# A change to a kernel

A Trainium2 kernel in Tile for eight cores. Each change is traced through the code before it is run; then its result is given, and at the end why.

## The inputs

From the reference program:

~~~python
D_MODEL = 2048
BATCH = 1
SEQ = 128
DEPTH = 2
DEC_BATCH = 1
DEC_SEQ = 128
PAST_LEN = 128
GRID_W = 64
A_WIDTH = 1024
A_HEADS = 8
A_DK = A_WIDTH // A_HEADS
A_DV = A_WIDTH // A_HEADS
B_WIDTH = 1024
B_GROUPS = 4
B_CHUNK = 128
C_GROUPS = 4
SCAN_CHUNK = 64
D_FF = 5632
CONV_W = 3
N_HGRN_LAYERS = (DEPTH + 1) // 2
IN_WIDTH_0 = 5 * A_WIDTH + 2 * B_WIDTH
IN_SPLITS = (A_WIDTH, 2 * A_WIDTH, 3 * A_WIDTH, 4 * A_WIDTH, 5 * A_WIDTH, 5 * A_WIDTH + B_WIDTH)
EPS = 1e-6
kernel_name = 'hybrid_hgrn2_gmlp_fnet_convffn_diffusion_step'
_first_inputs = setup_float32
_narrow_inputs = setup_float32
~~~

The reference program's inputs, by name, type and shape, before any split over the cores:

~~~text
x_prompt: bfloat16 [1, 128, 2048]
x_sample: bfloat16 [1, 128, 2048]
state_l0_hgrn: bfloat16 [1, 2, 8, 128, 128]
c: bfloat16 [1, 2048]
c_ctx: bfloat16 [2048]
mod_w_0: bfloat16 [2048, 12288]
mod_b_0: bfloat16 [12288]
norm1_0: bfloat16 [2048]
w_in_0: bfloat16 [2048, 7168]
hgrn_lb: bfloat16 [2, 2, 1024]
hgrn_gnorm_0: bfloat16 [128]
gmlp_vnorm_0: bfloat16 [1024]
gmlp_ws_0: bfloat16 [4, 128, 128]
gmlp_bs_0: bfloat16 [4, 128]
w_out_0: bfloat16 [2048, 2048]
norm2_0: bfloat16 [2048]
ffn_up_0: bfloat16 [2048, 11264]
ffn_conv_w_0: bfloat16 [3, 11264]
ffn_conv_b_0: bfloat16 [11264]
ffn_down_0: bfloat16 [5632, 2048]
mod_w_1: bfloat16 [2048, 12288]
mod_b_1: bfloat16 [12288]
norm1_1: bfloat16 [2048]
w_out_1: bfloat16 [2048, 2048]
norm2_1: bfloat16 [2048]
ffn_up_1: bfloat16 [2048, 11264]
ffn_conv_w_1: bfloat16 [3, 11264]
ffn_conv_b_1: bfloat16 [11264]
ffn_down_1: bfloat16 [5632, 2048]
final_norm: bfloat16 [2048]
~~~

## The kernel

This version passes the check below. Parts that the changes do not touch are left out, as marked.

~~~python
import numpy as np
import ml_dtypes
from concourse import mybir
import concourse.bass as bass
BF = mybir.dt.bfloat16
F = mybir.dt.float32
U16 = mybir.dt.uint16
AF = mybir.ActivationFunctionType
ALU = mybir.AluOpType
EPS = 1e-6
GROUPS = [list(range(8))]
def input_shard_spec():
    return {}
def _tables():
    f = np.arange(512, dtype=np.float64)
    ang = 2 * np.pi * np.outer(f, f) / 512.0
    cc, ss = np.cos(ang) / 16.0, np.sin(ang) / 16.0
# ... lines 18 to 30 left out
def kernel(tc, ins, outs):
    nc = tc.nc
    v, s, g, pe, sp = nc.vector, nc.scalar, nc.gpsimd, nc.tensor, nc.sync
    dft_np, const_np, pm_np = _tables()
    dft_d = nc.inline_tensor(dft_np, "dft_tab")
    const_d = nc.inline_tensor(const_np, "const_tab")
    pm_d = nc.inline_tensor(pm_np, "pair_tab")
    W2 = 4
    pid = sp.partition_id()
    vpid = v.partition_id()
    spid = s.partition_id()
    NG = 4
    from contextlib import ExitStack
    with ExitStack() as st:
        cp = st.enter_context(tc.sbuf_pool(name="cp", bufs=1))
        wp = st.enter_context(tc.sbuf_pool(name="wp", bufs=10))
        k1 = st.enter_context(tc.sbuf_pool(name="k1", bufs=1))
        kr = st.enter_context(tc.sbuf_pool(name="kr", bufs=2))
# ... lines 49 to 51 left out
        ka = sa.enter_context(tc.sbuf_pool(name="ka", bufs=1))
        kp = sa.enter_context(tc.sbuf_pool(name="kpa", bufs=2))
        hist, wp2, wcnt = [], [], [0]
        def throttle(ins):
            hist.append(ins)
            if len(hist) > 3:
                tc.add_manual_dep(ins.ins, hist[-4].ins.name, mybir.DependencyInfo(mybir.DependencyClass.Sync, mybir.DependencyReason.DATA), reason="dma depth")
# ... lines 59 to 63 left out
        def psA():
            return pa.tile([128, 512], F, name="acc", tag="acc")
        def psS():
            return pb.tile([128, 512], F, name="sm", tag="sm")
        def psT():
# ... lines 69 to 76 stand in the diff
        v.memset(onesb[:], 1.0)
        onesf = cp.tile([128, 128], F, name="onesf")
        v.memset(onesf[:], 1.0)
# ... lines 80 to 88 stand in the diff
        g.memset(rowsE[:], 0.0)
        g.memset(rowsA[:], 0.0)
        g.memset(rowsB[:], 0.0)
        sct = [cp.tile([128, 2, 64], BF, name=f"sct{t}") for t in range(2)]
        vz = [cp.tile([128, 2, 128], BF, name=f"vz{t}") for t in range(2)]
        msg = [ka.tile([128, 8, 128], BF, name=f"msg{t}") for t in range(2)]
        for t in range(2):
            g.memset(msg[t][:], 0.0)
            g.memset(sct[t][:], 0.0)
            g.memset(vz[t][:], 0.0)
        small = []
        def load(out, in_):
            throttle(sp.dma_start(out=out, in_=in_))
            if small:
                o, i = small.pop(0)
                sp.dma_start(out=o, in_=i)
# ... lines 105 to 110 stand in the diff
            wv = w[:].rearrange("p (k c) -> p k c", c=256)
            src = modw[l][:, bass.ds(pid * 256 + j * 2048, 256)].rearrange("(p k) c -> p k c", k=16)
            for h in range(NG):
                n = 16 // NG
                load(wv[:, n * h:n * h + n, :], src[:, n * h:n * h + n, :])
            return wv
        wm_sc = load_mod(0, 1)
# ... lines 118 to 132 stand in the diff
        row(rowsA, 38, ins["hgrn_gnorm_0"][:].unsqueeze(0), 1)
        row(rowsA, 39, ins["gmlp_vnorm_0"][bass.ds(pid * 128, 128)].unsqueeze(0), 1)
        wsr = cp.tile([128, 128], BF, name="wsr")
        small.append((wsr[:], ins["gmlp_ws_0"][bass.ds(pid // 2, 1), :, :].rearrange("a p q -> (a p) q")))
        bsB = cp.tile([128, 128], BF, name="bsB")
        small.append((bsB[:], ins["gmlp_bs_0"][bass.ds(pid // 2, 1), :].to_broadcast([128, 128])))
        pm = cp.tile([128, 8], F, name="pm")
        small.append((pm[:], pm_d[bass.ds(pid, 1), :].to_broadcast([128, 8])))
        st0 = cp.tile([128, 2, 128], BF, name="st0")
        small.append((st0[:], ins["state_l0_hgrn"][0, :, bass.ds(pid, 1), :, :].rearrange("d a k v -> k (d a) v")))
# ... lines 143 to 151 stand in the diff
            for h in range(2):
                o = 5632 * h
                row(rowsB, b0 + 15 * h, cw[:, bass.ds(pid * 704 + o, 640)].rearrange("t (i c) -> t i c", c=128), 15)
# ... lines 155 to 165 stand in the diff
            return tile[:, 0:8 * n].rearrange("p (r f) -> p r f", f=n)
        def bcast(dst, src, repeat=None, rearrange=None):
            sem = cc.sems[semi[0]]
            semi[0] += 1
            inc = cc.remote_dma_broadcast_einops(dst, src, remote_sem=sem, repeat=repeat, rearrange=rearrange)
            cc.wait_inc(sem, inc, acquire=[dst])
        def rsqrt(out, in_, scale):
# ... lines 173 to 182 stand in the diff
            p = psT()
            pe.transpose(p[:, 0:128], rt[:], ident)
            c = cp.tile([128, 128], F, name=nm)
# ... lines 186 to 188 left out
        modv = [cp.tile([128, 12, 2], F, name=f"modv{l}") for l in range(2)]
        g2h = [cp.tile([128, 2, 2], F, name=f"g2h{l}") for l in range(2)]
        svec = [[cp.tile([128, 2, 2], F, name=f"svec{l}{i}") for i in range(2)] for l in range(2)]
        pay = [[[cp.tile([128, 260], BF, name=f"pay{t}{l}{i}") for i in range(2)] for l in range(2)] for t in range(2)]
        def mod_mm(l, j, wv):
            p = psS()
            for ct in range(2):
                for k in range(16):
                    pe.matmul(p[:, 2 * ct:2 * ct + 2], wv[:, k, ct * 128:(ct + 1) * 128], sc[:, :, k], start=k == 0, stop=k == 15)
            mb = colE[:, 2 * j:2 * j + 2] if l == 0 else colA[:, 12 + 2 * j:14 + 2 * j]
            mv = modv[l][:, 2 * j:2 * j + 2, :]
            v.tensor_tensor(mv, p[:, 0:4].rearrange("p (a b) -> p a b", b=2), mb.unsqueeze(2).to_broadcast([128, 2, 2]), op=ALU.add)
            if j == 5:
                v.tensor_scalar(g2h[l][:], mv, 0.5, None, op0=ALU.mult)
            if j in (1, 4):
# ... lines 204 to 246 stand in the diff
            w = wtile()
            wv = w[:].rearrange("p (k c) -> p k c", c=256)
            src = win[:, bass.ds(pid * 896 + o * 128, 256)].rearrange("(k p) c -> p k c", p=128)
            for h in range(NG):
                m = 16 // NG
                load(wv[:, m * h:m * h + m, :], src[:, m * h:m * h + m, :])
            for i in range(2):
                wblk.append([wv[:, k, i * 128:(i + 1) * 128] for k in range(16)])
        wc = []
        src = win[:, bass.ds(pid * 896 + 512, 384)].rearrange("(k p) c -> p k c", p=128)
        for q_ in range(2):
            w = wtile()
            wv = w[:, 0:3072].rearrange("p (k c) -> p k c", c=384)
            for h in range(2):
                load(wv[:, 4 * h:4 * h + 4, :], src[:, 8 * q_ + 4 * h:8 * q_ + 4 * h + 4, :])
# ... lines 262 to 279 stand in the diff
            rcv.append(r_)
        colA = columns(rowsA, "colA")
        p = psT()
# ... lines 283 to 357 stand in the diff
            KT = kp.tile([128, 2, 128], BF, name="KT", tag="KT")
            s.copy(KT[:].rearrange("p a b -> p (a b)"), pk[:, 0:256])
            psc = psS()
# ... lines 361 to 372 left out
            kvr = pkv[:].rearrange("p (d c x) -> p d c x", d=2, c=2)
            for d in range(2):
                if t == 1:
                    pe.matmul(kvr[:, d, first[d], :], KT[:, d, :], V[:, first[d], :], start=True, stop=True)
                else:
                    pe.matmul(kvr[:, d, :, :], KT[:, d, :], V[:], start=True, stop=True)
            s1 = kp.tile([128, 2, 128], F, name="s1", tag="s1")
            sq1 = kp.tile([128, 2, 128], BF, name="sq1", tag="sq1")
            sq0 = kp.tile([128, 2, 128], BF, name="sq0", tag="sq0")
# ... lines 382 to 393 stand in the diff
                mm = [(V[:, c, :], sct[t][:, d, :]) for d in range(2)]
                for d in range(2):
                    if c != first[d]:
                        mm.append((sq1[:, d, :], Q[:, d, r_]))
                    elif t == 1:
                        mm.append((sq0[:, d, :], Q[:, d, r_]))
                for n_, (lw, rw) in enumerate(mm):
                    pe.matmul(po[:, r_], lw, rw, start=n_ == 0, stop=n_ == len(mm) - 1)
            sqo = kp.tile([128, 128], BF, name="sqo", tag="sqo")
            s.activation(sqo[:], po[:, 0:128], AF.Square)
# ... lines 404 to 429 stand in the diff
            bcast(vdst[t][:], vss[:], repeat="R p f -> S p R f")
# ... lines 431 to 444 stand in the diff
                fs = kp.tile([128, 2, 128], F, name="fs", tag="fs", bufs=1)
# ... lines 446 to 453 stand in the diff
            wv = w[:].rearrange("p (k c) -> p k c", c=256)
            src = ins[f"w_out_{l}"][:, bass.ds(pid * 256, 256)].rearrange("(k p) c -> p k c", p=128)
            for h in range(NG):
                n = 16 // NG
                load(wv[:, n * h:n * h + n, :], src[:, n * h:n * h + n, :])
# ... lines 459 to 466 stand in the diff
                for k in range(16):
# ... lines 468 to 497 stand in the diff
            for h in range(2):
                w = wtile()
                wv = w[:].rearrange("p (k c) -> p k c", c=256)
                src = up[:, bass.ds(pid * 704 + 5632 * h, 256)].rearrange("(k p) c -> p k c", p=128)
                for q_ in range(NG):
                    n = 16 // NG
                    load(wv[:, n * q_:n * q_ + n, :], src[:, n * q_:n * q_ + n, :])
                wA.append(wv)
            wB = []
            for q_ in range(4):
                w = wtile()
                wv = w[:, 0:3584].rearrange("p (k h c) -> p k h c", h=2, c=448)
                for h in range(2):
                    src = up[:, bass.ds(pid * 704 + 5632 * h + 256, 448)].rearrange("(k p) c -> p k c", p=128)
# ... lines 512 to 514 left out
        def load_down(l):
            dn = ins[f"ffn_down_{l}"]
            wd = []
            for i in range(3):
                w = wtile()
                wv = w[:].rearrange("p (k c) -> p k c", c=2048)
                for k in range(2):
                    kk = 2 * i + k
# ... lines 523 to 526 left out
        def up_steps(l, t, wts, dst):
# ... lines 528 to 532 left out
            rbs = {}
# ... lines 534 to 537 left out
            def col(kind, half, tile):
                if tile == 5:
                    c = base + (30 + kind if kind < 3 else 43)
# ... lines 541 to 555 stand in the diff
                p = psA()
                for i, (half, tile) in enumerate(grp):
                    for k in range(16):
                        if half == 2:
                            for h in range(2):
                                pe.matmul(p[64 * h:64 * h + 64, i * 129:(i + 1) * 129], wB[k // 4][:, k % 4, h, 384:448], hx_tile(dst, k), start=k == 0, stop=k == 15)
# ... lines 562 to 568 stand in the diff
                v.tensor_tensor(ub[:, 0:n, :, 1:T + 1], pv[:, :, 0:128].rearrange("p i (r c) -> p i r c", r=r), rb[:].rearrange("p (r c) -> p r c", r=r).unsqueeze(1).to_broadcast([128, n, r, T]), op=ALU.mult)
                bs = kp.tile([128, 3], F, name="bs", tag="bs")
                for e_ in (0, T + 1):
                    v.tensor_scalar(ub[:, 0:n, :, e_], pv[:, :, 128:129].to_broadcast([128, n, r]), -1.0, None, op0=ALU.mult)
                cv = kp.tile([128, 3, r, T], F, name="cv", tag=f"cv{t}")
                for i, (half, tile) in enumerate(grp):
# ... lines 575 to 594 left out
        def down_steps(l, t, wd, act, dst):
            part = k1.tile([128, 2048], BF, name="part", tag=f"part{t}")
            def step(b):
                p = psA()
                for c in range(4):
                    ct = 4 * b + c
                    for i in range(6):
                        n = 128 if i < 5 else 64
                        pe.matmul(p[:, c * 128:(c + 1) * 128], wd[i][0:n, ct * 128:(ct + 1) * 128], act[0:n, i, :], start=i == 0, stop=i == 5)
                if b % 2:
                    v.tensor_copy(part[:, 512 * b:512 * b + 512], p[:])
                else:
                    s.copy(part[:, 512 * b:512 * b + 512], p[:])
                if b == 3:
                    bcast(slots(dst, 256), part[:], rearrange="R p (S c) -> S p R c")
            return [lambda b=b: step(b) for b in range(4)]
# ... lines 611 to 615 left out
        def fourier(t, src, dst):
            hg = kp.tile([128, 2, 2, 129], BF, name="hg", tag="hg")
            v.tensor_copy(hg[:].rearrange("p a b c -> p a (b c)"), slots(src, 260)[:, bass.ds(vpid // 2 * 2, 2), 0:258])
            rq = row_scale(src, 260)
# ... lines 620 to 639 left out
        def final(t, x, dst):
            xf = kp.tile([128, 2, 128], BF, name="xf", tag="xf")
            for ct in range(2):
                v.tensor_scalar(xf[:, ct, :], x[:, ct, :], colA[:, 32 + ct:33 + ct], None, op0=ALU.mult)
            xg = kp.tile([128, 258], BF, name="xgo", tag="xgo")
            send_ss(x, xg[:, 256:258])
            pt = psT()
            for ct in range(2):
                pe.transpose(pt[:, ct * 128:(ct + 1) * 128], xf[:, ct, :], ident)
            v.tensor_copy(xg[:, 0:256], pt[:, 0:256])
            bcast(slots(dst, 258), xg[:], repeat="R p f -> S p R f")
            rq = row_scale(dst, 258)
            yo = k1.tile([128, 2048], BF, name="yo", tag=f"part{t}")
            v.tensor_scalar(yo[:].rearrange("p (r f) -> p r f", f=256), slots(dst, 258)[:, :, 0:256], rq[:], None, op0=ALU.mult)
            sp.dma_start(out=outs[t][0, :, :], in_=yo[:])
        fsb = gla(0)
        mod_mm(0, 2, load_mod(0, 2))
        wo = load_wo(0)
# ... lines 658 to 680 stand in the diff
        colB = columns(rowsB, "colB")
        wsums = []
        for l in range(2):
            b0 = 44 * l
            ws_ = cp.tile([128, 11, 2], F, name=f"wsum{l}")
            for h in range(2):
                v.tensor_tensor(ws_[:, 0:5, h], colB[:, b0 + 15 * h:b0 + 15 * h + 5], colB[:, b0 + 15 * h + 5:b0 + 15 * h + 10], op=ALU.add)
                v.tensor_tensor(ws_[:, 0:5, h], ws_[:, 0:5, h], colB[:, b0 + 15 * h + 10:b0 + 15 * h + 15], op=ALU.add)
            v.tensor_tensor(ws_[:, 10, 0:1], colB[:, b0 + 30:b0 + 31], colB[:, b0 + 31:b0 + 32], op=ALU.add)
            v.tensor_tensor(ws_[:, 10, 0:1], ws_[:, 10, 0:1], colB[:, b0 + 32:b0 + 33], op=ALU.add)
            wsums.append(ws_)
# ... lines 692 to 704 stand in the diff
        w5 = load_mod(0, 5)
        wd = load_down(0)
        mod_mm(0, 5, w5)
        run(down_steps(0, 0, wd, a0, adst[0][2]))
        for d in range(2):
            sp.dma_start(out=outs[2][0, d].rearrange("r k v -> k r v"), in_=stdst[:].rearrange("p r (d v) -> p r d v", d=2)[:, :, d, :])
        dft = k1.tile([128, 4, 512], BF, name="dft")
# ... lines 712 to 721 left out
        def s_sum(l, t, a):
            def f_():
                x[t] = ffn_sum(l, t, adst[t][a], x[t])
            return f_
        def s_out(t):
            def f_():
                x[t] = out_proj(1, t, wo1[0], adst[t][1], x[t])
            return f_
        def s_mods(*js):
            def f_():
                for j in js:
                    mod_mm(1, j, m1[j])
            return f_
        pre_a()
        s_mods(1, 0)()
# ... lines 737 to 753 stand in the diff
~~~

## The check

Each version is built for the chip and then run in the instruction-level simulator with its race detector on. The run must end, and the outputs must be finite and agree with the reference within bounds. A version can fail by a data race, a semaphore race, a deadlock, NaN or inf, wrong values, a read of memory that it has not written, or a refusal by the build. The simulator fills memory that was never written with NaN and refuses most reads of bytes that still belong to an earlier tile. Tile gives a tile its slot at its first write; tiles of one tag take their slots in the order in which the code first writes them, while other ready work may be reordered; a deadlock over slots is found when the kernel is built.

## Change 1, to the kernel above

~~~diff
--- before.py
+++ after.py
@@ -69,8 +69,6 @@
             return pb.tile([128, 1024], BF, name="smt", tag="sm")
         def bc_mid(ap, n):
             return ap.unsqueeze(1).to_broadcast([ap.shape[0], n, ap.shape[1]])
-        eps = cp.tile([128, 1], F, name="eps")
-        v.memset(eps[:], EPS)
         ones = cp.tile([128, 1], BF, name="ones")
         v.memset(ones[:], 1.0)
         onesb = cp.tile([128, 128], BF, name="onesb")
@@ -80,9 +78,13 @@
         mhalf = cp.tile([128, 1], F, name="mhalf")
         v.memset(mhalf[:], -0.5)
         identf = cp.tile([128, 128], F, name="identf")
-        cmask = cp.tile([128, 256], F, name="cmask")
-        v.memset(cmask[:], 1.0)
-        v.memset(cmask[:].rearrange("p (c t) -> p c t", t=64)[:, :, 0:1], 0.0)
+        rst = cp.tile([128, 4, 33], F, name="rst")
+        v.memset(rst[:], 0.0)
+        v.memset(rst[:, :, 0:1], 1.0)
+        fx = [ka.tile([128, 2, 4, 33], F, name=f"fx{t}") for t in range(2)]
+        for t in range(2):
+            v.memset(fx[t][:, 0, :, 32:33], 0.0)
+            v.memset(fx[t][:, 1, :, 0:1], 0.0)
         rowsE = cp.tile([128, 128], BF, name="rowsE")
         rowsA = cp.tile([128, 128], BF, name="rowsA")
         rowsB = cp.tile([128, 128], BF, name="rowsB")
@@ -105,6 +107,15 @@
         craw = cp.tile([128, 2, 16], BF, name="craw")
         sp.dma_start(out=craw[:, 0, :], in_=ins["c_ctx"][:].rearrange("(p k) -> p k", k=16))
         sp.dma_start(out=craw[:, 1, :], in_=ins["c"][0, :].rearrange("(p k) -> p k", k=16))
+        xin = [ins["x_prompt"][0], ins["x_sample"][0]]
+        xo = [cp.tile([128, 256], BF, name=f"xo{t}") for t in range(2)]
+        for t in range(2):
+            sp.dma_start(out=xo[t][:], in_=xin[t][:, bass.ds(pid * 256, 256)])
+        consts = cp.tile([128, 512], BF, name="consts")
+        sp.dma_start(out=consts[:], in_=const_d[:, :])
+        v.tensor_copy(identf[:], consts[:, 256:384])
+        seqC, seqS = consts[:, 0:128], consts[:, 128:256]
+        ident = consts[:, 256:384]
         modw = [ins["mod_w_0"], ins["mod_w_1"]]
         def load_mod(l, j):
             w = wtile()
@@ -118,15 +129,6 @@
         sp.dma_start(out=rowsE[0:12, :], in_=ins["mod_b_0"][:].rearrange("(j c) -> j c", j=6)[:, bass.ds(pid * 256, 256)].rearrange("j (a c) -> j a c", a=2))
         sp.dma_start(out=rowsE[12:14, :], in_=ins["norm1_0"][bass.ds(pid * 256, 256)].rearrange("(a c) -> a c", a=2))
         wm_sh = load_mod(0, 0)
-        consts = cp.tile([128, 512], BF, name="consts")
-        sp.dma_start(out=consts[:], in_=const_d[:, :])
-        v.tensor_copy(identf[:], consts[:, 256:384])
-        seqC, seqS = consts[:, 0:128], consts[:, 128:256]
-        ident = consts[:, 256:384]
-        xin = [ins["x_prompt"][0], ins["x_sample"][0]]
-        xt = [ka.tile([128, 2048], BF, name=f"xt{t}") for t in range(2)]
-        for t in range(2):
-            load(xt[t][:], xin[t][:, :])
         def row(tile, r0, src, n):
             small.append((tile[r0:r0 + n, :], src))
         row(rowsA, 34, ins["hgrn_lb"][:, :, bass.ds(pid * 128, 128)], 4)
@@ -143,9 +145,6 @@
         for i, nm in enumerate(["norm2_0", "norm1_1", "norm2_1", "final_norm"]):
             row(rowsA, 26 + 2 * i, ins[nm][bass.ds(pid * 256, 256)].rearrange("(a c) -> a c", a=2), 2)
         row(rowsA, 12, ins["mod_b_1"][:].rearrange("(j c) -> j c", j=6)[:, bass.ds(pid * 256, 256)].rearrange("j (a c) -> j a c", a=2), 12)
-        xo = [cp.tile([128, 256], BF, name=f"xo{t}") for t in range(2)]
-        for t in range(2):
-            small.append((xo[t][:], xin[t][:, bass.ds(pid * 256, 256)]))
         for l in range(2):
             cw, cb = ins[f"ffn_conv_w_{l}"], ins[f"ffn_conv_b_{l}"]
             b0 = 44 * l
@@ -155,11 +154,10 @@
                 row(rowsB, b0 + 33 + 5 * h, cb[bass.ds(pid * 704 + o, 640)].rearrange("(i c) -> i c", c=128), 5)
                 small.append((rowsB[b0 + 30:b0 + 33, 64 * h:64 * h + 64], cw[:, bass.ds(pid * 704 + o + 640, 64)]))
                 small.append((rowsB[b0 + 43:b0 + 44, 64 * h:64 * h + 64], cb[bass.ds(pid * 704 + o + 640, 64)].unsqueeze(0)))
-        mdst = k1.tile([128, 8, 8], F, name="mdst")
         vdst = [k1.tile([128, 8, 1], F, name=f"vdst{t}") for t in range(2)]
         adst = [[k1.tile([128, 2080], BF, name=f"adst{t}{i}") for i in range(3)] for t in range(2)]
         stdst = k1.tile([128, 8, 256], BF, name="stdst")
-        allo = [mdst[:], stdst[:]] + [x[:] for x in vdst + adst[0] + adst[1]]
+        allo = [stdst[:]] + [x[:] for x in vdst + adst[0] + adst[1]]
         cc = st.enter_context(tc.collective(replica_groups=GROUPS, shared_outs=allo, sems=24))
         semi = [0]
         def slots(tile, n):
@@ -173,10 +171,8 @@
             v.tensor_scalar(out, in_, scale, EPS, op0=ALU.mult, op1=ALU.add)
             g.tensor_tensor(out, out, mhalf[:], op=ALU.pow)
         ce = cp.tile([128, 2, 16], F, name="ce")
-        v.tensor_scalar(ce[:], craw[:], -40.0, None, op0=ALU.max)
-        s.activation(ce[:], ce[:], AF.Exp, scale=-1.0)
-        s.activation(ce[:], ce[:], AF.Ln, bias=1.0)
-        s.activation(ce[:], ce[:], AF.Exp, scale=-1.0)
+        s.activation(ce[:], craw[:], AF.Tanh, scale=0.5)
+        v.tensor_scalar(ce[:], ce[:], 0.5, 0.5, op0=ALU.mult, op1=ALU.add)
         sc = cp.tile([128, 2, 16], BF, name="sc")
         v.tensor_tensor(sc[:], ce[:], craw[:], op=ALU.mult)
         def columns(rt, nm):
@@ -204,43 +200,56 @@
                 i = j // 4
                 nw = colE[:, 12:14] if l + i == 0 else colA[:, 24 + 4 * l + 2 * i:26 + 4 * l + 2 * i]
                 v.scalar_tensor_tensor(svec[l][i][:], mv, 1.0, nw.unsqueeze(2).to_broadcast([128, 2, 2]), op0=ALU.add, op1=ALU.mult)
-            if j in (0, 3) and l + j > 0:
+            if j in (0, 3):
                 for t in range(2):
                     v.tensor_copy(pay[t][l][j // 3][:, 0:258].rearrange("p (a b) -> p a b", b=129)[:, :, 128], mv[:, :, t])
         mod_mm(0, 1, wm_sc)
         mod_mm(0, 0, wm_sh)
-        msrc = cp.tile([128, 2, 2, 2], F, name="msrc")
-        v.tensor_copy(msrc[:, :, 0, :], svec[0][0][:])
-        v.tensor_copy(msrc[:, :, 1, :], modv[0][:, 0:2, :])
-        bcast(mdst[:], msrc[:].rearrange("p a b c -> p (a b c)"), repeat="R p f -> S p R f")
-        h1 = []
+        def residual(l, j, t, p, x):
+            xn = kr.tile([128, 2, 128], F, name="xr", tag=f"xr{t}", bufs=2)
+            for ct in range(2):
+                v.scalar_tensor_tensor(xn[:, ct, :], p[:, ct * 128:(ct + 1) * 128], (g2h[l][:, ct, t:t + 1] if j == 5 else modv[l][:, 2 * j + ct, t:t + 1]), x[:, ct, :], op0=ALU.mult, op1=ALU.add)
+            return xn
+        def send_ss(x, out):
+            sqx = kr.tile([128, 2, 128], BF, name="sqx", tag="sqx")
+            s.activation(sqx[:], x[:], AF.Square)
+            pss = psS()
+            for ct in range(2):
+                pe.matmul(pss[:, 0:1], sqx[:, ct, :], ones[:], start=ct == 0, stop=ct == 1)
+            v.tensor_copy(out[:, 0:1], pss[:, 0:1])
+            v.tensor_tensor(out[:, 1:2], pss[:, 0:1], out[:, 0:1], op=ALU.subtract)
+        def send(l, i, t, x, dst):
+            pl = pay[t][l][i]
+            for ct in range(2):
+                v.tensor_scalar(pl[:, ct * 129:ct * 129 + 128], x[:, ct, :], svec[l][i][:, ct, t:t + 1], None, op0=ALU.mult)
+            send_ss(x, pl[:, 258:260])
+            bcast(slots(dst, 260), pl[:], repeat="R p f -> S p R f")
+        def row_scale(dst, n):
+            rq = kr.tile([128, 1], F, name="rq", tag="rq")
+            v.reduce_sum(rq[:], slots(dst, n)[:, :, n - 2:n], axis=mybir.AxisListType.XY)
+            rsqrt(rq[:], rq[:], 1.0 / 2048)
+            return rq
+        def hx_tile(dst, k, n=129):
+            return slots(dst, 260)[:, k // 2, (k % 2) * 129:(k % 2) * 129 + n]
+        def scales(dst):
+            rq = row_scale(dst, 260)
+            dg = kr.tile([128, 128], F, name="dg", tag="dg")
+            v.tensor_scalar(dg[:], identf[:], rq[:], None, op0=ALU.mult)
+            pr = psS()
+            pe.matmul(pr[:, 0:128], onesf[:], dg[:], start=True, stop=True)
+            rb = kr.tile([128, 128], F, name="rb", tag="rb")
+            s.copy(rb[:], pr[:, 0:128])
+            return rb
+        x0T = []
         for t in range(2):
-            ss = cp.tile([128, 2], F, name=f"xss{t}")
-            junk = kp.tile([128, 1024], BF, name="junk", tag="junk", bufs=1)
-            s.activation(junk[:], xt[t][:, 0:1024], AF.Square, accum_out=ss[:, 0:1])
-            junk2 = kp.tile([128, 1024], BF, name="junk2", tag="junk2", bufs=1)
-            v.scalar_tensor_tensor(junk2[:], xt[t][:, 1024:2048], 1.0, xt[t][:, 1024:2048], op0=ALU.mult, op1=ALU.mult, accum_out=ss[:, 1:2])
-            ln = cp.tile([128, 1], F, name=f"xln{t}")
-            v.tensor_tensor(ln[:], ss[:, 0:1], ss[:, 1:2], op=ALU.add)
-            rsqrt(ln[:], ln[:], 1.0 / 2048)
-            xs = xt[t]
-            for h in range(2):
-                v.tensor_scalar(xs[:, 1024 * h:1024 * h + 1024], xt[t][:, 1024 * h:1024 * h + 1024], ln[:], None, op0=ALU.mult)
-            xn = ka.tile([128, 16, 128], BF, name=f"h1{t}")
-            for h in range(2):
-                p = psT()
-                for k in range(8):
-                    pe.transpose(p[:, k * 128:(k + 1) * 128], xs[:, (8 * h + k) * 128:(8 * h + k + 1) * 128], ident)
-                for k in range(8):
-                    kk = 8 * h + k
-                    R, ct = kk // 2, kk % 2
-                    a = mdst[:, R, ct * 4 + t:ct * 4 + t + 1]
-                    b = mdst[:, R, ct * 4 + 2 + t:ct * 4 + 2 + t + 1]
-                    if k % 2 == 1:
-                        s.activation(xn[:, kk, :], p[:, k * 128:(k + 1) * 128], AF.Identity, scale=a, bias=b)
-                    else:
-                        v.tensor_scalar(xn[:, kk, :], p[:, k * 128:(k + 1) * 128], a, b, op0=ALU.mult, op1=ALU.add)
-            h1.append(xn)
+            p = psT()
+            for k in range(2):
+                pe.transpose(p[:, k * 128:(k + 1) * 128], xo[t][:, k * 128:(k + 1) * 128], ident)
+            x0 = cp.tile([128, 2, 128], F, name=f"x0T{t}")
+            v.tensor_copy(x0[:].rearrange("p a b -> p (a b)"), p[:, 0:256])
+            x0T.append(x0)
+        for t in range(2):
+            send(0, 0, t, x0T[t], adst[t][1])
         win = ins["w_in_0"]
         wblk = []
         for o, n in ((0, 2), (2, 2)):
@@ -262,18 +271,29 @@
             wc.append(wv)
         for i in range(3):
             wblk.append([wc[k // 8][:, k % 8, i * 128:(i + 1) * 128] for k in range(16)])
-        pp = [[psA(), psA()] for t in range(2)]
-        for grp in ((0, 1), (2, 3), (4, 5, 6)):
-            for t in range(2):
-                for i in grp:
-                    dst = pp[t][i // 4][:, (i % 4) * 128:(i % 4) * 128 + 128]
+        rcv = []
+        def proj(t):
+            rb = None
+            for grp in ((0, 1), (2, 3), (4, 5, 6)):
+                p = psA()
+                n = len(grp)
+                for j, i in enumerate(grp):
                     for k in range(16):
-                        pe.matmul(dst, wblk[i][k], h1[t][:, k, :], start=k == 0, stop=k == 15)
-                    if i % 2 == 0:
-                        v.tensor_copy(msg[t][:, bass.ds((vpid * 7 + i) % 8, 1), :], dst.unsqueeze(1))
+                        pe.matmul(p[:, j * 129:(j + 1) * 129], wblk[i][k], hx_tile(adst[t][1], k), start=k == 0, stop=k == 15)
+                if rb is None:
+                    rb = scales(adst[t][1])
+                pv = p[:, 0:129 * n].rearrange("p (i c) -> p i c", c=129)
+                wsh = kp.tile([128, 3], F, name="wsh", tag="wsh")
+                v.tensor_copy(wsh[:, 0:n], pv[:, :, 128])
+                pu = kp.tile([128, 3, 128], F, name="pu", tag="pu")
+                v.tensor_tensor(pu[:, 0:n, :], pv[:, :, 0:128], bc_mid(rb[:], n), op=ALU.mult)
+                for j, i in enumerate(grp):
+                    if j == 0:
+                        v.tensor_scalar(msg[t][:, bass.ds((vpid * 7 + i) % 8, 1), :], pu[:, j:j + 1, :], wsh[:, j:j + 1], None, op0=ALU.add)
                     else:
-                        s.copy(msg[t][:, bass.ds((spid * 7 + i) % 8, 1), :], dst.unsqueeze(1))
-        rcv = []
+                        s.activation(msg[t][:, bass.ds((spid * 7 + i) % 8, 1), :], pu[:, j:j + 1, :], AF.Identity, bias=wsh[:, j:j + 1])
+        for t in range(2):
+            proj(t)
         for t in range(2):
             r_ = slots(adst[t][2], 128)
             bcast(r_, msg[t][:].rearrange("p s c -> p (s c)"), rearrange="R p (S c) -> S p R c")
@@ -283,75 +303,65 @@
         pe.transpose(p[:, 0:128], wsr[:], ident)
         wsT = cp.tile([128, 128], BF, name="wsT")
         v.tensor_copy(wsT[:], p[:, 0:128])
-        lbp = cp.tile([128, 2, 2], F, name="lbp")
         lb4 = colA[:, 34:38].rearrange("p (d l) -> p d l", l=2)
-        v.tensor_tensor(lbp[:, 0, :].unsqueeze(2), lb4[:, :, 1:2], lb4[:, :, 0:1], op=ALU.subtract)
-        v.tensor_scalar(lbp[:, 0, :], lbp[:, 0, :], -40.0, 40.0, op0=ALU.max, op1=ALU.min)
-        v.tensor_scalar(lbp[:, 1, :], lbp[:, 0, :], -1.0, None, op0=ALU.mult)
-        s.activation(lbp[:], lbp[:], AF.Exp)
-        s.activation(lbp[:], lbp[:], AF.Ln, bias=1.0)
-        lb = cp.tile([128, 2], F, name="lb")
-        s.activation(lb[:], lbp[:, 0, :], AF.Exp, scale=-1.0)
-        lm = cp.tile([128, 2], F, name="lm")
-        v.tensor_scalar(lm[:], lbp[:, 1, :], -1.0, None, op0=ALU.mult)
+        lbd = cp.tile([128, 2], F, name="lbd")
+        v.tensor_tensor(lbd[:].unsqueeze(2), lb4[:, :, 0:1], lb4[:, :, 1:2], op=ALU.subtract)
+        s.activation(lbd[:], lbd[:], AF.Tanh, scale=0.5)
+        lbo = cp.tile([128, 2], F, name="lbo")
+        lbt = cp.tile([128, 2], F, name="lbt")
+        lbn = cp.tile([128, 2], F, name="lbn")
+        v.tensor_scalar(lbo[:], lbd[:], -0.25, 0.25, op0=ALU.mult, op1=ALU.add)
+        v.tensor_scalar(lbt[:], lbd[:], 0.25, 0.75, op0=ALU.mult, op1=ALU.add)
+        v.tensor_scalar(lbn[:], lbd[:], 0.25, -0.25, op0=ALU.mult, op1=ALU.add)
+        gn5 = cp.tile([128, 2], F, name="gn5")
+        v.tensor_scalar(gn5[:], colA[:, 38:40], 0.5, None, op0=ALU.mult)
         def typ(t, b, pr):
             return rcv[t][:, bass.ds((pr + (b + 1)) // 8 + b, 1), :]
-        def sig_neg(dst, src):
-            s.activation(dst, src, AF.Exp, scale=-1.0)
-            s.activation(src, dst, AF.Ln, bias=1.0)
+        def sub(tile, off, dims):
+            a = tile[:]
+            return bass.AP(tensor=a.tensor, offset=a.offset + off, ap=[list(a.ap[0])] + dims)
         def gla(t):
-            Z = kp.tile([128, 4, 128], F, name="Z", tag="Z")
+            E = kp.tile([128, 4, 128], F, name="E", tag="E")
             for i, b in enumerate((1, 2, 0, 4)):
-                v.tensor_scalar(Z[:, i:i + 1, :], typ(t, b, vpid), -40.0, None, op0=ALU.max)
+                s.activation(E[:, i:i + 1, :], typ(t, b, spid), AF.Tanh, scale=0.5)
             iv = kp.tile([128, 2, 128], BF, name="iv", tag="iv")
             for i, b in enumerate((3, 6)):
-                s.copy(iv[:, i:i + 1, :], typ(t, b, spid))
-            E = kp.tile([128, 4, 128], F, name="E", tag="E")
-            L = kp.tile([128, 4, 128], F, name="L", tag="L")
-            s.activation(E[:, 0:2], Z[:, 0:2], AF.Exp, scale=-1.0)
-            s.activation(L[:, 0:2], E[:, 0:2], AF.Ln, bias=1.0)
-            LF = kp.tile([128, 2, 128], F, name="LF", tag="LF")
-            for d in range(2):
-                s.activation(LF[:, d, :], E[:, d, :], AF.Ln, scale=lb[:, d:d + 1], bias=1.0)
-            v.tensor_tensor(LF[:], LF[:], L[:, 0:2], op=ALU.subtract)
-            U = kp.tile([128, 2, 128], F, name="U", tag="U")
-            g.tensor_tensor(U[:], Z[:, 0:2], L[:, 0:2], op=ALU.add)
-            s.activation(E[:, 2:4], Z[:, 2:4], AF.Exp, scale=-1.0)
-            s.activation(L[:, 2:4], E[:, 2:4], AF.Ln, bias=1.0)
-            s.activation(E[:, 2:4], L[:, 2:4], AF.Exp, scale=-1.0)
+                v.tensor_copy(iv[:, i:i + 1, :], typ(t, b, vpid))
             pv = psT()
             for i in range(2):
                 pe.transpose(pv[:, i * 128:(i + 1) * 128], iv[:, i, :], ident)
+            FX = fx[t]
+            KK = kp.tile([128, 2, 128], F, name="KK", tag="KK")
+            for d in range(2):
+                v.tensor_scalar(sub(FX, d * 66, [[33, 2], [133, 2], [1, 32]]), E[:, d, :].rearrange("p (c h t) -> p c h t", h=2, c=2), lbo[:, d:d + 1], lbt[:, d:d + 1], op0=ALU.mult, op1=ALU.add)
+                s.activation(KK[:, d, :], E[:, d, :], AF.Identity, scale=lbn[:, d:d + 1], bias=lbo[:, d:d + 1])
+            H = kp.tile([128, 2, 4, 33], F, name="H", tag="H")
+            rs_ = rst[:].rearrange("p a b -> p (a b)")
+            v.tensor_tensor_scan(sub(H, 132, [[1, 132]]), sub(FX, 132, [[1, 132]]), rs_, 0.0, op0=ALU.mult, op1=ALU.add)
+            v.tensor_tensor_scan(sub(H, 131, [[-1, 132]]), sub(FX, 131, [[-1, 132]]), rs_, 0.0, op0=ALU.mult, op1=ALU.add)
+            R = kp.tile([128, 2, 4, 33], F, name="R", tag="R")
+            v.tensor_scalar(R[:], H[:], 1e-37, None, op0=ALU.max)
+            v.reciprocal(R[:], R[:])
             V = vz[t]
             for c in range(2):
                 s.copy(V[64 * c:64 * c + 64, c, :], pv[64 * c:64 * c + 64, 0:128])
-            PR = kp.tile([128, 2, 128], F, name="PR", tag="PR")
-            v.tensor_tensor_scan(PR[:].rearrange("p a b -> p (a b)"), cmask[:], LF[:].rearrange("p a b -> p (a b)"), 0.0, op0=ALU.mult, op1=ALU.add)
-            C = kp.tile([128, 128], F, name="C", tag="C")
-            v.tensor_tensor(C[:], LF[:, 1, :], PR[:, 1, :], op=ALU.subtract)
-            BM = kp.tile([128, 2, 2, 64], F, name="BM", tag="BM")
-            Pf = PR[:, 0, :].rearrange("p (c t) -> p c t", c=2)
-            Pb = PR[:, 1, :].rearrange("p (c t) -> p c t", c=2)
-            Cb = C[:].rearrange("p (c t) -> p c t", c=2)
-            v.tensor_tensor(BM[:, 0], Pf, Pf[:, :, 31:32].to_broadcast([128, 2, 64]), op=ALU.subtract)
-            v.tensor_tensor(BM[:, 1], Cb, Cb[:, :, 32:33].to_broadcast([128, 2, 64]), op=ALU.subtract)
-            bmf = BM[:].rearrange("p d c t -> p d (c t)")
-            EP = kp.tile([128, 2, 128], F, name="EP", tag="EP")
-            s.activation(EP[:], bmf, AF.Exp)
-            v.tensor_tensor(U[:], U[:], bmf, op=ALU.add)
             K = kp.tile([128, 2, 128], BF, name="K", tag="K")
-            for d in range(2):
-                s.activation(K[:, d, :], U[:, d, :], AF.Exp, scale=-1.0, bias=lm[:, d:d + 1])
+            Q = kp.tile([128, 2, 128], BF, name="Q", tag="Q")
             q = kp.tile([128, 128], F, name="q", tag="q")
-            v.scalar_tensor_tensor(q[:].unsqueeze(1), E[:, 2:3, :], float(128 ** -0.5), typ(t, 0, vpid), op0=ALU.mult, op1=ALU.mult)
-            Q = kp.tile([128, 2, 128], BF, name="Q", tag="Q")
-            v.tensor_tensor(Q[:], EP[:], bc_mid(q[:], 2), op=ALU.mult)
-            SC = kp.tile([128, 3, 2, 2], F, name="SC", tag="SC")
-            v.tensor_copy(SC[:, 0, 0, :].unsqueeze(2), Pf[:, :, 31:32])
-            v.tensor_tensor(SC[:, 0, 1, :].unsqueeze(2), Pb[:, :, 63:64], Cb[:, :, 32:33], op=ALU.add)
-            v.tensor_copy(SC[:, 1], PR[:].rearrange("p d (c t) -> p d c t", c=2)[:, :, :, 63])
-            v.tensor_tensor(SC[:, 2], SC[:, 1], SC[:, 0], op=ALU.subtract)
-            s.activation(SC[:], SC[:], AF.Exp)
+            v.scalar_tensor_tensor(q[:].unsqueeze(1), E[:, 2:3, :], 1.0, typ(t, 0, vpid), op0=ALU.add, op1=ALU.mult)
+            def cut_(tile, off, ds, cs):
+                return sub(tile, off, [[ds, 2], [cs, 2], [1, 32]])
+            qs = 0.5 * float(128 ** -0.5)
+            v.tensor_tensor(cut_(K, 0, 160, 64), cut_(H, 1, 197, 33), cut_(KK, 0, 160, 64), op=ALU.mult)
+            v.tensor_tensor(cut_(K, 32, 96, 64), cut_(R, 133, -67, 33), cut_(KK, 32, 96, 64), op=ALU.mult)
+            v.scalar_tensor_tensor(cut_(Q, 32, 96, 64), cut_(H, 133, -67, 33), qs, cut_(q, 32, -32, 64), op0=ALU.mult, op1=ALU.mult)
+            v.scalar_tensor_tensor(cut_(Q, 0, 160, 64), cut_(R, 1, 197, 33), qs, cut_(q, 0, 32, 64), op0=ALU.mult, op1=ALU.mult)
+            SC1 = kp.tile([128, 2, 2], F, name="SC1", tag="SC1")
+            v.tensor_tensor(SC1[:].rearrange("p a b -> p (a b)"), H[:, 0, :, 0], H[:, 1, :, 32], op=ALU.mult)
+            def dec(i, d, c):
+                if i == 1:
+                    return SC1[:, d, c:c + 1]
+                return H[:, 0, 2 * d + c, 0:1] if (i == 0) == (d == 0) else H[:, 1, 2 * d + c, 32:33]
             pk = psT()
             for d in range(2):
                 pe.transpose(pk[:, d * 128:(d + 1) * 128], K[:, d, :], ident)
@@ -382,12 +392,12 @@
             for d in range(2):
                 c0, c1 = first[d], 1 - first[d]
                 if t == 0:
-                    v.tensor_scalar(s1[:, d, :], kvr[:, d, c0, :], SC[:, 2, d, c0:c0 + 1], None, op0=ALU.mult)
+                    v.tensor_scalar(s1[:, d, :], kvr[:, d, c0, :], dec(2, d, c0), None, op0=ALU.mult)
                 else:
-                    v.tensor_scalar(sq0[:, d, :], st0[:, d, :], SC[:, 0, d, c0:c0 + 1], None, op0=ALU.mult)
-                    v.tensor_scalar(s1[:, d, :], st0[:, d, :], SC[:, 1, d, c0:c0 + 1], None, op0=ALU.mult)
-                    v.scalar_tensor_tensor(s1[:, d, :], kvr[:, d, c0, :], SC[:, 2, d, c0:c0 + 1], s1[:, d, :], op0=ALU.mult, op1=ALU.add)
-                v.tensor_scalar(sq1[:, d, :], s1[:, d, :], SC[:, 0, d, c1:c1 + 1], None, op0=ALU.mult)
+                    v.tensor_scalar(sq0[:, d, :], st0[:, d, :], dec(0, d, c0), None, op0=ALU.mult)
+                    v.tensor_scalar(s1[:, d, :], st0[:, d, :], dec(1, d, c0), None, op0=ALU.mult)
+                    v.scalar_tensor_tensor(s1[:, d, :], kvr[:, d, c0, :], dec(2, d, c0), s1[:, d, :], op0=ALU.mult, op1=ALU.add)
+                v.tensor_scalar(sq1[:, d, :], s1[:, d, :], dec(0, d, c1), None, op0=ALU.mult)
             po = psS()
             for c in range(2):
                 r_ = slice(64 * c, 64 * c + 64)
@@ -404,26 +414,23 @@
             prs = psS()
             pe.matmul(prs[:, 0:128], onesb[:], sqo[:], start=True, stop=True)
             rs = kp.tile([128, 128], F, name="rs", tag="rs")
-            s.activation(rs[:], prs[:, 0:128], AF.Ln, scale=1.0 / 128, bias=eps[:])
-            s.activation(rs[:], rs[:], AF.Exp, scale=-0.5)
+            v.tensor_scalar(rs[:], prs[:, 0:128], 1.0 / 128, EPS, op0=ALU.mult, op1=ALU.add)
+            g.tensor_tensor(rs[:], rs[:], mhalf[:].to_broadcast([128, 128]), op=ALU.pow)
             sg = kp.tile([128, 128], F, name="sg", tag="sg")
-            v.scalar_tensor_tensor(sg[:].unsqueeze(1), E[:, 3:4, :], colA[:, 38:39], typ(t, 4, vpid), op0=ALU.mult, op1=ALU.mult)
+            v.scalar_tensor_tensor(sg[:].unsqueeze(1), E[:, 3:4, :], 1.0, typ(t, 4, vpid), op0=ALU.add, op1=ALU.mult)
             ab = k1.tile([128, 2, 128], BF, name=f"ab{t}")
             to = kp.tile([128, 128], F, name="to", tag="to")
-            v.tensor_tensor(to[:], po[:, 0:128], sg[:], op=ALU.mult)
+            v.scalar_tensor_tensor(to[:], po[:, 0:128], gn5[:, 0:1], sg[:], op0=ALU.mult, op1=ALU.mult)
             xg = kp.tile([128, 2, 128], F, name="xg", tag="xg")
             v.tensor_copy(xg[:, 0, :], pv[:, 128:256])
             v.tensor_copy(xg[:, 1:2, :], typ(t, 5, vpid))
             x2 = kp.tile([128, 2, 128], F, name="x2", tag="x2")
-            g.tensor_tensor(x2[:], xg[:], xg[:], op=ALU.mult)
-            v.tensor_scalar(x2[:], x2[:], 0.044715 * 1.5957691216057308, 1.5957691216057308, op0=ALU.mult, op1=ALU.add)
-            g.tensor_tensor(x2[:], x2[:], xg[:], op=ALU.mult)
-            v.tensor_scalar(x2[:], x2[:], -40.0, None, op0=ALU.max)
-            s.activation(x2[:], x2[:], AF.Exp, scale=-1.0)
-            s.activation(x2[:], x2[:], AF.Ln, bias=1.0)
-            s.activation(x2[:], x2[:], AF.Exp, scale=-1.0)
+            s.activation(x2[:], xg[:], AF.Square)
+            v.tensor_scalar(x2[:], x2[:], 0.044715, 1.0, op0=ALU.mult, op1=ALU.add)
+            v.tensor_tensor(x2[:], x2[:], xg[:], op=ALU.mult)
+            s.activation(x2[:], x2[:], AF.Tanh, scale=0.7978845608028654)
             gl = kp.tile([128, 2, 128], F, name="gl", tag="gl")
-            v.tensor_tensor(gl[:], x2[:], xg[:], op=ALU.mult)
+            v.scalar_tensor_tensor(gl[:], x2[:], 1.0, xg[:], op0=ALU.add, op1=ALU.mult)
             vss = kp.tile([128, 1], F, name="vss", tag="vss")
             vj = kp.tile([128, 128], F, name="vj", tag="vj")
             v.scalar_tensor_tensor(vj[:], gl[:, 0, :], 1.0, gl[:, 0, :], op0=ALU.mult, op1=ALU.mult, accum_out=vss[:])
@@ -431,14 +438,14 @@
             vs2 = kp.tile([128, 1], F, name="vs2", tag="vs2")
             v8 = kp.tile([128, 8], F, name="v8", tag="v8")
             v.scalar_tensor_tensor(v8[:], vdst[t][:].rearrange("p a b -> p (a b)"), 1.0, pm[:], op0=ALU.mult, op1=ALU.mult, accum_out=vs2[:])
-            rsqrt(vs2[:], vs2[:], 1.0 / 256)
+            rsqrt(vs2[:], vs2[:], 1.0 / 1024)
             vn = kp.tile([128, 128], BF, name="vn", tag="vn")
             v.tensor_scalar(vn[:], gl[:, 0, :], vs2[:], None, op0=ALU.mult)
             pm_ = psS()
             pe.matmul(pm_[:, 0:128], vn[:], wsT[:], start=True, stop=True)
             mx = kp.tile([128, 128], F, name="mx", tag="mx")
             v.scalar_tensor_tensor(mx[:], pm_[:, 0:128], colA[:, 39:40], bsB[:], op0=ALU.mult, op1=ALU.add)
-            v.tensor_tensor(ab[:, 1, :], mx[:], gl[:, 1, :], op=ALU.mult)
+            v.scalar_tensor_tensor(ab[:, 1, :], mx[:], 0.5, gl[:, 1, :], op0=ALU.mult, op1=ALU.mult)
             v.tensor_tensor(ab[:, 0, :], to[:], rs[:], op=ALU.mult)
             bcast(slots(adst[t][0], 256), ab[:].rearrange("p a b -> p (a b)"), repeat="R p f -> S p R f")
             if t == 0:
@@ -446,8 +453,8 @@
                 fsb = k1.tile([128, 2, 128], BF, name="fsb")
                 for d in range(2):
                     c1 = 1 - first[d]
-                    v.tensor_scalar(fs[:, d, :], s1[:, d, :], SC[:, 1, d, c1:c1 + 1], None, op0=ALU.mult)
-                    v.scalar_tensor_tensor(fsb[:, d, :], kvr[:, d, c1, :], SC[:, 2, d, c1:c1 + 1], fs[:, d, :], op0=ALU.mult, op1=ALU.add)
+                    v.tensor_scalar(fs[:, d, :], s1[:, d, :], dec(1, d, c1), None, op0=ALU.mult)
+                    v.scalar_tensor_tensor(fsb[:, d, :], kvr[:, d, c1, :], dec(2, d, c1), fs[:, d, :], op0=ALU.mult, op1=ALU.add)
                 return fsb
         def load_wo(l):
             w = wtile()
@@ -459,8 +466,6 @@
             return wv
         def ag_tile(dst, k):
             return slots(dst, 256)[:, k // 2, (k % 2) * 128:(k % 2) * 128 + 128]
-        def hx_tile(dst, k, n=129):
-            return slots(dst, 260)[:, k // 2, (k % 2) * 129:(k % 2) * 129 + n]
         def out_proj(l, t, wv, dst, x):
             p = psS()
             for ct in range(2):
@@ -468,30 +473,6 @@
                     wk = (k % 2) * 8 + k // 2 if l == 0 else k
                     pe.matmul(p[:, ct * 128:(ct + 1) * 128], wv[:, wk, ct * 128:(ct + 1) * 128], ag_tile(dst, k), start=k == 0, stop=k == 15)
             return residual(l, 2, t, p, x)
-        def residual(l, j, t, p, x):
-            xn = kr.tile([128, 2, 128], F, name="xr", tag=f"xr{t}", bufs=2)
-            for ct in range(2):
-                v.scalar_tensor_tensor(xn[:, ct, :], p[:, ct * 128:(ct + 1) * 128], (g2h[l][:, ct, t:t + 1] if j == 5 else modv[l][:, 2 * j + ct, t:t + 1]), x[:, ct, :], op0=ALU.mult, op1=ALU.add)
-            return xn
-        def send_ss(x, out):
-            sqx = kr.tile([128, 2, 128], BF, name="sqx", tag="sqx")
-            s.activation(sqx[:], x[:], AF.Square)
-            pss = psS()
-            for ct in range(2):
-                pe.matmul(pss[:, 0:1], sqx[:, ct, :], ones[:], start=ct == 0, stop=ct == 1)
-            v.tensor_copy(out[:, 0:1], pss[:, 0:1])
-            v.tensor_tensor(out[:, 1:2], pss[:, 0:1], out[:, 0:1], op=ALU.subtract)
-        def send(l, i, t, x, dst):
-            pl = pay[t][l][i]
-            for ct in range(2):
-                v.tensor_scalar(pl[:, ct * 129:ct * 129 + 128], x[:, ct, :], svec[l][i][:, ct, t:t + 1], None, op0=ALU.mult)
-            send_ss(x, pl[:, 258:260])
-            bcast(slots(dst, 260), pl[:], repeat="R p f -> S p R f")
-        def row_scale(dst, n):
-            rq = kr.tile([128, 1], F, name="rq", tag="rq")
-            v.reduce_sum(rq[:], slots(dst, n)[:, :, n - 2:n], axis=mybir.AxisListType.XY)
-            rsqrt(rq[:], rq[:], 1.0 / 2048)
-            return rq
         def load_up(l):
             up = ins[f"ffn_up_{l}"]
             wA = []
@@ -541,15 +522,6 @@
                 else:
                     c = base + (15 * half + kind * 5 + tile if kind < 3 else 33 + 5 * half + tile)
                 return colB[:, c:c + 1]
-            def scales():
-                rq = row_scale(dst, 260)
-                dg = kr.tile([128, 128], F, name="dg", tag="dg")
-                v.tensor_scalar(dg[:], identf[:], rq[:], None, op0=ALU.mult)
-                pr = psS()
-                pe.matmul(pr[:, 0:128], onesf[:], dg[:], start=True, stop=True)
-                rb = kr.tile([128, 128], F, name="rb", tag="rb")
-                s.copy(rb[:], pr[:, 0:128])
-                return rb
             def step(gi):
                 grp = [(0, gi), (1, gi)] + ([(2, 5)] if gi == 4 else [])
                 n = len(grp)
@@ -562,7 +534,7 @@
                         else:
                             pe.matmul(p[:, i * 129:(i + 1) * 129], lhs(half, tile, k), hx_tile(dst, k), start=k == 0, stop=k == 15)
                 if gi == 0:
-                    rbs[0] = scales()
+                    rbs[0] = scales(dst)
                 rb = rbs[0]
                 pv = p[:, 0:129 * n].rearrange("p (i c) -> p i c", c=129)
                 ub = kp.tile([128, 3, r, T + 2], F, name="ub", tag=f"ub{t}")
@@ -658,23 +630,15 @@
         mod_mm(0, 4, load_mod(0, 4))
         gla(1)
         mod_mm(0, 3, load_mod(0, 3))
-        bcast(stdst[:], fsb[:].rearrange("p a b -> p (a b)"), repeat="R p f -> S p R f")
         sa.close()
         k1 = st.enter_context(tc.sbuf_pool(name="kb", bufs=1, reuse_waits="tile"))
         kp = st.enter_context(tc.sbuf_pool(name="kpb", bufs=2, reuse_waits="tile"))
         wp2.append(st.enter_context(tc.sbuf_pool(name="wp2", bufs=W2, reuse_waits="tile")))
-        x0T = []
-        for t in range(2):
-            p = psT()
-            for k in range(2):
-                pe.transpose(p[:, k * 128:(k + 1) * 128], xo[t][:, k * 128:(k + 1) * 128], ident)
-            x0 = cp.tile([128, 2, 128], F, name=f"x0T{t}")
-            v.tensor_copy(x0[:].rearrange("p a b -> p (a b)"), p[:, 0:256])
-            x0T.append(x0)
         x = [None, None]
         for t in range(2):
             x[t] = out_proj(0, t, wo, adst[t][0], x0T[t])
             send(0, 1, t, x[t], adst[t][1])
+        bcast(stdst[:], fsb[:].rearrange("p a b -> p (a b)"), repeat="R p f -> S p R f")
         while small:
             o, i = small.pop(0)
             sp.dma_start(out=o, in_=i)
@@ -692,13 +656,6 @@
         def run(steps):
             for f_ in steps:
                 f_()
-        def weave(main, side):
-            side = list(side)
-            for i, f_ in enumerate(main):
-                f_()
-                if i >= 1 and side:
-                    side.pop(0)()
-            run(side)
         wts = load_up(0)
         a0, u0 = up_steps(0, 0, wts, adst[0][1])
         run(u0)
@@ -737,17 +694,24 @@
         def mixer(t):
             return [s_sum(0, t, 2), lambda: send(1, 0, t, x[t], adst[t][0]), lambda: fourier(t, adst[t][0], adst[t][1]),
                     lambda: None, s_out(t), lambda: send(1, 1, t, x[t], adst[t][2])]
-        a1, u1 = up_steps(0, 1, wts, adst[1][1])
         side = mixer(0)
         side[4:4] = [s_mods(2, 4, 3)]
-        main = list(u1)
-        weave(main + down_steps(0, 1, wd, a1, adst[1][2]), side)
+        run(side)
+        a1, u1 = up_steps(0, 1, wts, adst[1][1])
+        run(u1)
+        run(down_steps(0, 1, wd, a1, adst[1][2]))
+        run(mixer(1))
         wts = load_up(1)
         w5 = load_mod(1, 5)
         wd = load_down(1)
         a0, u0 = up_steps(1, 0, wts, adst[0][2])
-        weave(u0 + [lambda: mod_mm(1, 5, w5)] + down_steps(1, 0, wd, a0, adst[0][0]), mixer(1))
+        run(u0)
+        mod_mm(1, 5, w5)
+        run(down_steps(1, 0, wd, a0, adst[0][0]))
+        s_sum(1, 0, 0)()
+        final(0, x[0], adst[0][1])
         a1, u1 = up_steps(1, 1, wts, adst[1][2])
-        weave(u1 + down_steps(1, 1, wd, a1, adst[1][0]), [lambda: None, s_sum(1, 0, 0), lambda: final(0, x[0], adst[0][1])])
+        run(u1)
+        run(down_steps(1, 1, wd, a1, adst[1][0]))
         s_sum(1, 1, 0)()
         final(1, x[1], adst[1][1])
~~~

### Trace

1. The hunks, in the diff's order.
 - `eps` goes; `cmask` goes; `rst` [128,4,33] (cp) and `fx{t}` [128,2,4,33] (ka) arrive with memsets.
 - `xo` and `consts` loads move up; `xt` goes; `mdst` leaves `allo`.
 - `ce` becomes a tanh form.
 - `j in (0, 3)` now fills `pay[t][0][0]`; helpers move up; `x0T` is built early; `send(0, 0, ...)` goes to `adst[t][1]`.
 - `proj(t)` uses psA, 129-column groups, `wsh`, `pu`, and `msg`.
 - `lbo/lbt/lbn/gn5` replace `lb/lm`; `gla` uses tanh, two scans, `H`, `R`, `SC1`, `dec`.
 - The gated norm and the GELU are rewritten, with `rsqrt(..., 1.0 / 1024)`.
 - The `stdst` broadcast moves after the sends; `weave` goes and stages run in sequence.

2. Are all bytes of `FX` written before the scans? Writes go to `d*66 + 33c + 133h + t`. With d=0, c=0: h=0 covers 0..31, h=1 covers 133..164. With d=1, c=1: 99..130 and 232..263. The memsets cover column 32 of half 0 (32, 65, 98, 131) and column 0 of half 1 (132, 165, 198, 231). All 264 words are covered, and `rst` is fully set.

3. What do the scans yield? The forward one runs 132..263: word 132 gives 0*state+1 = 1, word 133 gives f32, and so on, so H[1,s,j] is the product of f32..f(31+j). The reverse one starts at 131: FX is 0 and `rst` word 0 is 1, so H[0,s,32]=1 and H[0,s,t] is the product of ft..f31. Word 33 of `rst` meets word 98, also a zero, so each restart lands. H is completely written.

4. Do the cuts match the old exponents? For d=0, t<32, the old EP is exp(P_t-P_31) = 1/H[0,c,t+1], and `cut_(R, 1, ...)` starts at 1. For d=1, t>=32, it is 1/H[1,2+c,t-32], at word 198 = 1+197. For d=0, t>=32, it is H[1,c,t-31], word 133; for d=1, t<32, H[0,2+c,t], word 66 = 133-67. K takes the inverse in each block. Destinations 0/160 and 32/128 select the same halves; the last word is 160+64+31 = 255. q offsets 32/0 and 0/32 agree.

5. Gate constants: with T = tanh((l0-l1)/2), lb=(1+T)/2. f = lb+(1-lb)(1+th)/2 needs slope .25-.25T and offset .75+.25T, which `lbo` and `lbt` hold. KK = lbo(1-th), with `lbn` = -lbo. `dec(0,0,c)` is H[0,c,0], `dec(0,1,c)` is H[1,2+c,32], `dec(2,...)` the opposite half, and `SC1` the product: the old SC entries. The floor 1e-37 keeps R finite. Query: `qs` carries the 0.5 for (1+th).

6. Could `proj` break its PSUM group or its scale? Three groups fill 387 fp32 columns, within the 512 of one bank. The groups run one after another, each finished before the next starts, so clearing the bank's written-bits costs nothing; the Trainium skill's PSUM page limits that danger to groups open at once. Column 128 of each block is W times the shift, filled by `pay` at j=0; rb scales the rest, and `wsh` is added. `svec[0][0]` comes from `mod_mm(0, 1, ...)` earlier.

7. Can a peer overwrite `adst[t][1]` with `send(0, 1, ...)` while it is read here? That peer's send needs `adst[t][0]` from every core, including this one's `ab`. `ab` needs this core's received `msg`, which follows its `proj` matmuls and `row_scale`. The chain closes it.

8. Are there enough collective semaphores? Printed broadcasts come to 2 sends, 2 msg, 2 vss, 2 ab, 2 sends, 1 state, 2 down, 4 mixer sends, 2 down, 2 final = 21; with one per `fourier` (its lines are left out) 23 of 24. `fsb` lies in the first `k1`, which `sa.close()` does not close, so its later broadcast reads live bytes.

9. Does the sequential order starve weight slots? `run(side)` takes `s_mods(2, 4, 3)` before `u1` frees `wts`. Printed live tiles: 6 for `wts`, 3 for `wd`, plus `wo1` and three modulation tiles, 13 against 10+4 slots. The `wtile` body and the prefetch order are left out, so no failure can be shown here.

10. The GELU: x2 = tanh(0.79788(x+0.044715x^3)), then `(x2 + 1) * xg`, so `gl` is twice the GELU g. Who removes the factor? For the second half, `v.scalar_tensor_tensor(ab[:, 1, :], mx[:], 0.5, gl[:, 1, :], ...)` removes it: 0.5*2g.

11. For the first half: `vss` sums gl squared, that is 4S where the old version had S. `rsqrt(vs2[:], vs2[:], 1.0 / 1024)` gives (4S/1024+EPS)^-0.5 = (S/256+EPS)^-0.5, exactly the old factor. Then `vn = gl[:, 0, :] * vs2` is 2g times that factor: twice the old `vn`.

12. Is the 2 cancelled further on? `pm_` is vn times `wsT`, whose lines are unchanged. `mx = pm_ * colA[:, 39:40] + bsB` uses the full norm weight. `gn5` halves columns 38 and 39, but only `gn5[:, 0:1]` is read, in `to`; its second column, half the vnorm weight, has no reader. The 0.5 in `ab` belongs to the other half's gl. So the mixed spatial term doubles while `bsB` does not: old m+b, new 2m+b.

13. The gated-norm side, by contrast, closes: `sg` = (1+th)*gate with `gn5[:, 0:1]` restoring 0.5, and `rs` is the mean-square power -0.5. The fp32 `pow` on GpSimd reads only SBUF.

14. Weighing: addressing, initialisation and cross-core order close on printed lines; the slot question has hidden lines and shows no cycle. The doubled `vn` happens on every core, both streams and every schedule, is finite, and feeds `w_out_0` and both outputs through the residual. The forecast is finite but wrong values, short of certainty only if the spatial weights were small enough for the bounds to hide it.

Verdict before the run: it gives wrong values (chance of passing: 7 in 100).

### Result

The version was refused by the build.

~~~text
AssertionError: scalar_tensor_tensor: in0 lowers to [[264, 128], [-67, 2], [33, 2], [1, 32]], which has 3 free dimensions of more than one element; the compiler back end takes at most two besides the partition dimension (contiguous dimensions merge: slice or rearrange the operand so that they do, or issue one scalar_tensor_tensor per outer index) (the compiler back end: "ScalarTensorTensor instruction requires 2D or 3D inputs")
~~~

## Trying a fix

The message quotes `in0` of a `scalar_tensor_tensor`: steps -67, 33 and 1, counts 2, 2 and 32, partition step 264. That is `cut_(H, 133, -67, 33)` in the first new `Q` write, and H holds 2*4*33 = 264 words. Neither 33 to 1 over 32 words nor -67 to 33 merges, so three free dimensions stand where two are allowed. The second `Q` write, with `cut_(R, 1, 197, 33)`, has the same slip. The `K` writes use `tensor_tensor` and were traced earlier without refusal. The repair issues each `Q` operation once per `d`, adding `d` times the outer step to each offset; this keeps `qs` and the fusion. Separately, steps 11 and 12 found doubled `vn` and no later 0.5 for it; `mx` is to read `gn5[:, 1:2]`, the otherwise unread half vnorm weight.

~~~diff
--- before.py
+++ after.py
@@ -355,6 +355,9 @@
             v.tensor_tensor(cut_(K, 0, 160, 64), cut_(H, 1, 197, 33), cut_(KK, 0, 160, 64), op=ALU.mult)
             v.tensor_tensor(cut_(K, 32, 96, 64), cut_(R, 133, -67, 33), cut_(KK, 32, 96, 64), op=ALU.mult)
-            v.scalar_tensor_tensor(cut_(Q, 32, 96, 64), cut_(H, 133, -67, 33), qs, cut_(q, 32, -32, 64), op0=ALU.mult, op1=ALU.mult)
-            v.scalar_tensor_tensor(cut_(Q, 0, 160, 64), cut_(R, 1, 197, 33), qs, cut_(q, 0, 32, 64), op0=ALU.mult, op1=ALU.mult)
+            def cut1(tile, off, cs):
+                return sub(tile, off, [[cs, 2], [1, 32]])
+            for d in range(2):
+                v.scalar_tensor_tensor(cut1(Q, 32 + 96 * d, 64), cut1(H, 133 - 67 * d, 33), qs, cut1(q, 32 - 32 * d, 64), op0=ALU.mult, op1=ALU.mult)
+                v.scalar_tensor_tensor(cut1(Q, 160 * d, 64), cut1(R, 1 + 197 * d, 33), qs, cut1(q, 32 * d, 64), op0=ALU.mult, op1=ALU.mult)
             SC1 = kp.tile([128, 2, 2], F, name="SC1", tag="SC1")
             v.tensor_tensor(SC1[:].rearrange("p a b -> p (a b)"), H[:, 0, :, 0], H[:, 1, :, 32], op=ALU.mult)
@@ -445,5 +448,5 @@
             pe.matmul(pm_[:, 0:128], vn[:], wsT[:], start=True, stop=True)
             mx = kp.tile([128, 128], F, name="mx", tag="mx")
-            v.scalar_tensor_tensor(mx[:], pm_[:, 0:128], colA[:, 39:40], bsB[:], op0=ALU.mult, op1=ALU.add)
+            v.scalar_tensor_tensor(mx[:], pm_[:, 0:128], gn5[:, 1:2], bsB[:], op0=ALU.mult, op1=ALU.add)
             v.scalar_tensor_tensor(ab[:, 1, :], mx[:], 0.5, gl[:, 1, :], op0=ALU.mult, op1=ALU.mult)
             v.tensor_tensor(ab[:, 0, :], to[:], rs[:], op=ALU.mult)
~~~

Each `Q` operand now has counts 2 and 32 beside the partitions. The offsets 32/128, 133/66, 0/160, 1/198 and the `q` pairs cover the same words, so no byte is lost or read unwritten. Halving the norm weight turns 2m+b back into m+b. No tile or semaphore is added. The remaining risk is what the early refusal hid: weight slots in the sequential order, and races around the reused collective buffers, both partly on left-out lines. Chance of passing: 77 in 100.

The patched version passed the check.

The run confirms that the patched version builds and passes; it was not run on a chip. Together the hunks cure both faults for the check. The `Q` hunk was not run without the `mx` hunk, so no run shows that the doubled `vn` would have failed the bounds. Nothing of the change is given up; each `gla` call issues four `Q` instructions instead of two. Scaling `q` by `qs` first and using `tensor_tensor`, as `K` does, would be another way; it was not run.

## Why change 1 failed

The deciding rule comes from the build's message: an input of `scalar_tensor_tensor` may keep at most two free dimensions of more than one element after merging. An outer dimension merges only where its step equals the inner step times the inner count. Before the change, `Q` was a `tensor_tensor` of `EP` with `bc_mid(q[:], 2)`, and the scale went in with `q`, over one run of 128 elements.

The second fault has its own rule, from the algebra: when data carry a factor of 2 and the normaliser is corrected to its old value, the normalised result keeps the 2, and something later, here the norm weight, must remove it. Before the change `gl` was the plain GELU, so the full vnorm weight was right.

On a chip. The build refuses this version, so no program exists and nothing reaches a chip.

The trace in hindsight. Step 4 is where the refusal was missed. Its offsets are all right, but it asked only "Do the cuts match the old exponents?", never whether `scalar_tensor_tensor` may take `[[ds, 2], [cs, 2], [1, 32]]`. The dimensions could be counted before the run; the limit itself is known here only from the message. Step 14 repeated the omission with "addressing, initialisation and cross-core order close". The verdict, wrong values, foresaw a failure but named the wrong kind: the version never ran.

Steps 10 to 12 named a second fault, and their algebra holds. The build stopped before any values existed, and the patched version mends both faults at once, so wrong values from the doubled `vn` alone were never run.

Step 9 left the weight slots open. The patched version keeps the sequential order and passes, so that order brings no deadlock over slots.

To carry over. For each `scalar_tensor_tensor` input, whether hand-built, sliced or rearranged, merge the free dimensions by their steps and counts; more than two left is refused, even where `tensor_tensor` accepts the same pattern.
